# A change to a kernel

A Trainium2 kernel in raw Bass. Each change is traced through the code before it is run; then its result is given, and at the end why.

## The inputs

From the reference program:

~~~python
D_MODEL = 1024
BATCH = 1
SEQ = 256
DEPTH = 1
DEC_BATCH = 1
DEC_SEQ = 512
PAST_LEN = 128
GRID_W = 64
N_MEM = 256
ATT_HEADS = 8
ATT_KV_HEADS = 2
HEAD_DIM = 64
ATT_WIDTH = ATT_HEADS * HEAD_DIM
KV_WIDTH = ATT_KV_HEADS * HEAD_DIM
Q_BLOCK = 128
ROPE_THETA = 10000.0
ROPE_AXIS_DIM = HEAD_DIM // 2
CONV_WIDTH = D_MODEL - ATT_WIDTH
CONV_KSIZE = 31
MIX_WIDTH = ATT_WIDTH + CONV_WIDTH
IN_WIDTH = ATT_WIDTH + 2 * KV_WIDTH + 2 * CONV_WIDTH
MEM_HEADS = 4
MEM_HEAD_DIM = D_MODEL // MEM_HEADS
N_GROUPS = 4
EXPERTS_PER_GROUP = 8
N_EXPERTS = N_GROUPS * EXPERTS_PER_GROUP
TOP_K = 2
D_EXPERT = 256
LN_EPS = 1e-5
RMS_EPS = 1e-6
DEEPNORM_ALPHA = (2.0 * DEPTH) ** 0.25
DEEPNORM_BETA = (8.0 * DEPTH) ** -0.25
kernel_name = 'hybrid_bidir_encoder_gqa_conformer_hmoe'
~~~

The reference program's inputs, by name, type and shape:

~~~text
x_prompt: float32 [1, 256, 1024]
x_sample: float32 [1, 512, 1024]
mem_prompt: float32 [1, 256, 1024]
mem_sample: float32 [1, 256, 1024]
ln_in_g: float32 [1024]
ln_in_b: float32 [1024]
ln_mem_g: float32 [1024]
ln_mem_b: float32 [1024]
w_in: float32 [1, 1024, 1792]
q_norm_g: float32 [1, 64]
k_norm_g: float32 [1, 64]
conv_w: float32 [1, 31, 512]
conv_b: float32 [1, 512]
conv_ln_g: float32 [1, 512]
conv_ln_b: float32 [1, 512]
w_mix_out: float32 [1, 1024, 1024]
ln1_g: float32 [1, 1024]
ln1_b: float32 [1, 1024]
w_cq: float32 [1, 1024, 1024]
w_ck: float32 [1, 1024, 1024]
w_cv: float32 [1, 1024, 1024]
w_co: float32 [1, 1024, 1024]
ln2_g: float32 [1, 1024]
ln2_b: float32 [1, 1024]
w_router_g: float32 [1, 1024, 4]
b_router_g: float32 [1, 4]
w_router_e: float32 [1, 4, 1024, 8]
b_router_e: float32 [1, 4, 8]
w_e_gate: float32 [1, 32, 1024, 256]
w_e_up: float32 [1, 32, 1024, 256]
w_e_down: float32 [1, 32, 256, 1024]
ln3_g: float32 [1, 1024]
ln3_b: float32 [1, 1024]
~~~

## The kernel

This version passes the check below. Parts that the changes do not touch are left out, as marked.

~~~python
from contextlib import ExitStack
import concourse.bass as bass
from concourse import mybir
F32 = mybir.dt.float32
I32 = mybir.dt.int32
U32 = mybir.dt.uint32
ALU = mybir.AluOpType
ACT = mybir.ActivationFunctionType
AX = mybir.AxisListType
P = 128
D = 1024
KC = D // P
SEQS = ((0, 256), (256, 512))
T = sum(n for _, n in SEQS)
NT = T // P
# ... lines 16 to 22 left out
UW = T + 4 * PAD
# ... lines 24 to 29 left out
NE = GROUPS * EPG
# ... lines 31 to 35 left out
BLOCKS = T // C
# ... lines 37 to 75 left out
def expert_blocks():
# ... lines 77 to 88 left out
    assert pos == NE and sorted(ranks) == list(range(NE - FIXED))
# ... lines 90 to 102 left out
def plan_banks():
    place, used, turn = {}, [0] * 8, {}
    def take(kind, key):
        banks = {"mm": (0, 1, 2, 3), "tr": (4, 5), "pv": (6, 7)}[kind]
        b = banks[turn.get(kind, 0) % len(banks)]
        turn[kind] = turn.get(kind, 0) + 1
        place[key] = (b, used[b])
        used[b] += 1
    for i in range(NT):
        for j in range(2):
            take("tr", ("hT", 0, i, j))
    take("tr", "cpar")
    for i in range(MT):
        for j in range(2):
            take("tr", ("mT", i, j))
    for c in range(CC):
        for s in range(2):
            take("mm", ("a", c, s))
            take("mm", ("g", c, s))
    for what, i in QKV_ORDER:
        take("mm", (what, i))
    turn["mm"] += turn["mm"] % 2
    for key in ("qT", "kT"):
        turn["tr"] += turn["tr"] % 2
    def qk(i):
        take("tr", ("qT", i))
        take("tr", ("kT", i))
    qk(0)
    qk(1)
    for k in range(STEPS + 3):
        if k < STEPS:
            take("mm", ("sS", 2 * k))
            take("mm", ("sS", 2 * k + 1))
        if 2 <= k < STEPS + 2:
            take("tr", ("sT", 2 * k - 4))
            take("tr", ("sT", 2 * k - 3))
        if k >= 4 and k % 2 == 0:
            take("pv", ("sO", (k - 4) // 2))
        for i in QKT_AT.get(k, ()):
            qk(i)
        if CK_AT.get(k, 1) % 2 == 0:
            take("pv", ("ck", CK_AT[k] // 2))
        for what, at in (("mean", MEAN_AT), ("var", VAR_AT)):
            if k == at:
                take("mm", (what, 0))
                take("mm", (what, 1))
    for i in range(NT):
        for j in range(2):
            take("mm", ("mix", i, j))
    for i in range(MT):
        for j in range(2):
            take("tr", ("hT", 1, i, j))
    for i in range(MT):
        for j in range(2):
            take("mm", ("cv", i, j))
    for i in range(MT, NT):
        for j in range(2):
            take("tr", ("hT", 1, i, j))
    for c in range(KC):
        for s in range(2):
            take("mm", ("cq", c, s))
    for u in range(len(CROSS)):
        take("mm", ("xS", u))
        take("tr", ("xT", u))
    for n in range(CROSS[-1][0] + 1):
        for j in range(2):
            take("pv", ("xO", n, j))
    for i in range(NT + 1):
        for j in range(2):
            if i < NT:
                take("mm", ("co", i, j))
        for j in range(2):
            if i >= 1:
                take("tr", ("hT", 2, i - 1, j))
    take("pv", "route")
# ... lines 178 to 186 stand in the diff
def encoder(nc, x, mem, w_slabs, lnp, rope_cos, rope_sin, q_gain, k_gain, cpar_dram, w_router, b_router,
            w_gate, w_up, w_down, y):
    place, bank_uses = plan_banks()
    slab_names = [n for n, _ in w_slabs]
    h2_dram = nc.dram_tensor("h2_rows", [T, D], F32).ap()
    pair_dram = nc.dram_tensor("pair_rows", [2 * T, D], F32).ap()
    table_dram = nc.dram_tensor("slot_table", [T * NE, 2], I32).ap()
    with ExitStack() as ctx:
        def sb(name, shape, dt=F32):
            return ctx.enter_context(nc.sbuf_tensor(name, shape, dt))
        def sem(name):
            return ctx.enter_context(nc.semaphore(name))
        ps = ctx.enter_context(nc.psum_tensor("ps", [P, 8, 512], F32))
        hres = sb("hres", [P, NT, D])
        hT = sb("hT", [P, KC * T])
        cat = sb("cat", [P, KC * T])
        early = sb("early", [P, 8192])
        scr = sb("scr", [P, 6144])
        ring = sb("ring", [P, 3, SLOT])
        gb = sb("gb", [P, 2, D])
        memx = sb("memx", [P, 2 * D])
        hTv = hT[:, :].rearrange("p (k t) -> p k t", k=KC)
        catv = cat[:, :].rearrange("p (k t) -> p k t", k=KC)
        upad = early[:, 0:CC * UW].rearrange("p (c t) -> p c t", c=CC)
        o = CC * UW
        qT = early[:, o:o + PAIRS * T].rearrange("p (c t) -> p c t", c=PAIRS)
        o += PAIRS * T
        kT = early[:, o:o + T]
        o += T
        vtok = early[:, o:o + NT * P].rearrange("p (i c) -> p i c", i=NT)
        assert o + NT * P <= 8192
        vm = early[:, 4096:8192].rearrange("p (i c) -> p i c", i=MT)
        gb1 = early[:, 0:2 * D].rearrange("p (a d) -> p a d", a=2)
        sig = scr[:, 0:2 * T].rearrange("p (c t) -> p c t", c=2)
        gbf = gb[:, :, :].rearrange("p a d -> p (a d)")
        mT = [a.rearrange("p (k t) -> p k t", k=4) for a in (gbf, scr[:, 2 * T:2 * T + 2048])]
        o = 2 * T + 2048
        mgb = scr[:, o:o + 2 * D].rearrange("p (a d) -> p a d", a=2)
        cos_raw = scr[:, o + 2 * D:o + 2 * D + 128].rearrange("p (i d) -> p i d", i=4)
        sin_raw = scr[:, o + 2 * D + 128:o + 2 * D + 256].rearrange("p (i d) -> p i d", i=4)
# ... lines 227 to 232 left out
        acc = cat[:, KC * T - CC * AW:KC * T].rearrange("p (c t) -> p c t", c=CC)
        convsq = early[:, 0:CC * T].rearrange("p (c t) -> p c t", c=CC)
        normed = convsq
        cstd = memx[:, 0:T]
# ... lines 237 to 256 left out
        before = sb("before", [P, P])
# ... lines 258 to 275 left out
        tvals = sb("tvals", [P, NT, 2, 2], I32)
        slots = sb("slots", [P, 2, NT], U32)
        tabs = sb("tabs", [P, 4, 2 * NE], U32)
        tab = sb("tab", [P, BLOCKS * NE * 2 + 2], I32)
        tinit = tab[:, 0:T * NE // P * 2]
# ... lines 281 to 315 left out
        capr = rv(NE, of="late")
        slotf, belowf = rv(NT, of="late"), rv(NT, of="late")
        cnt, keyc, rnk, capc, excess, blocksc, base = (rv(1, of="late") for _ in range(7))
# ... lines 319 to 323 left out
        tokf, pairf = rv(NT, of="fixed"), rv(NT, of="fixed")
# ... lines 325 to 349 left out
        h2_stored, route_exp, route_const, route_dve = sem("h2_stored"), sem("route_exp"), sem("route_const"), sem("route_dve")
        table_init, slots_ready, table_done, tab_in = sem("table_init"), sem("slots_ready"), sem("table_done"), sem("tab_in")
# ... lines 352 to 361 left out
        order_ready, ranked, scratch_done = sem("order_ready"), sem("ranked"), sem("scratch_done")
        hot_ready, tabs_done = sem("hot_ready"), sem("tabs_done")
# ... lines 364 to 367 left out
        def full(eng, key):
            b, n = place[key]
            eng.wait_ge(bank_full[b], n + 1)
            return ps[:, b, :]
        def was_read(eng, key):
            b, n = place[key]
# ... lines 374 to 376 left out
        def free(key):
            return bank_free[place[key][0]]
# ... lines 379 to 382 left out
        LN_X = list(range(NT))
# ... lines 384 to 391 left out
        def _(sp):
# ... lines 393 to 437 left out
            sp.dma_start(table_dram.rearrange("(p n) t -> p (n t)", p=P), tinit[:, :]).then_inc(table_init, 16)
# ... lines 439 to 452 left out
            def load_gu(b, e):
                for off, w in ((0, w_gate), (2048, w_up)):
                    sp.dma_start(wgu[b][:, off:off + 2048],
                                 w[bass.ds(e, 1)].rearrange("e (p k) f -> p (e k f)", p=P)).then_inc(wgu_in[b], 16)
            def load_d(b, e):
                sp.dma_start(wd[b], w_down[bass.ds(e, 1)].rearrange("e (p k) f -> p (e k f)", p=P)).then_inc(wd_in[b], 16)
# ... lines 459 to 477 left out
            sp.wait_ge(scratch_done, 1)
            load_gu(5, 5)
            sp.wait_ge(order_ready, 1)
# ... lines 481 to 489 left out
            sp.wait_ge(table_done, 16 * 2 * NT)
            sp.dma_start(tab[:, 0:BLOCKS * NE * 2].rearrange("p (b c) -> p b c", b=BLOCKS),
                         table_dram.rearrange("(b p e) t -> p b (e t)", p=P, b=BLOCKS)).then_inc(tab_in, 16)
            n_over = sp.value_load(ctl[0:1, 0:1], min_val=0, max_val=LIST)
            with sp.Fori(0, LIST // 2) as i:
                with sp.If(2 * i < n_over):
                    for b in range(2):
                        e = sp.value_load(ctl[0:1, bass.ds(1 + 2 * i + b, 1)], min_val=0, max_val=NE - 1)
# ... lines 498 to 501 left out
            for i in range(NT):
                for k in range(2):
                    n, r = 2 * i + k, k * T + i * P
# ... lines 505 to 517 left out
        def gb_wait(eng, n):
            if n in LN_M:
                eng.wait_ge(mgb_in, 32)
            elif n in LN_1:
# ... lines 522 to 524 left out
        def pool_coef(pool, n, link):
# ... lines 526 to 528 left out
            elif n >= 2:
# ... lines 530 to 571 left out
        def _(pool):
# ... lines 573 to 584 left out
            g.affine_select(out=ident[:, :], in_=ident[:, :], compare_op=ALU.not_equal, fill=1.0, base=0,
                            pattern=[[-1, P]], channel_multiplier=1).then_inc(const_pool, 1)
            g.affine_select(out=before[:, :], in_=ones[:, :], compare_op=ALU.is_gt, fill=0.0, base=0,
# ... lines 588 to 590 left out
            g.iota(tvals[:, :, :, 0], pattern=[[P, NT], [0, 2]], base=0, channel_multiplier=1).then_inc(const_pool, 1)
            g.iota(tvals[:, :, :, 1], pattern=[[P, NT], [T, 2]], base=0, channel_multiplier=1).then_inc(const_pool, 1)
            pool.wait_ge(const_pool, 8)
            link(g.iota(tab[:, BLOCKS * NE * 2:], pattern=[[0, 2]], base=BIG, channel_multiplier=0))
            g.iota(tinit[:, :], pattern=[[0, T * NE // P * 2]], base=BIG, channel_multiplier=0).then_inc(const_ready, 1)
# ... lines 596 to 633 left out
            for a, st in ((desc, (-1, EPG, EPG)), (eiota, (1, NE, 0)), (thr, (C, BLOCKS, 0)),
                          (bcol, (NE, BLOCKS, -BLOCKS * NE)), (riota[1], (1, P, 0)), (riota[2], (1, P, P)),
                          (krow, (-1, NE, NE - 1))):
                g.iota(a, pattern=[[st[0], st[1]]], base=st[2], channel_multiplier=0,
                       allow_small_or_imprecise_dtypes=True).then_inc(route_const, 1)
            g.iota(riotaD.rearrange("p (h r) -> p h r", h=2), pattern=[[0, 2], [1, P // 2]], base=0, channel_multiplier=0,
                   allow_small_or_imprecise_dtypes=True).then_inc(route_const, 1)
            g.iota(jb, pattern=[[-1, BLOCKS], [1, LIST]], base=0, channel_multiplier=0,
                   allow_small_or_imprecise_dtypes=True).then_inc(route_const, 1)
            g.iota(ecol, pattern=[[0, 1]], base=0, channel_multiplier=1,
                   allow_small_or_imprecise_dtypes=True).then_inc(route_const, 1)
            g.iota(kcol, pattern=[[0, 1]], base=NE - 1, channel_multiplier=-1,
                   allow_small_or_imprecise_dtypes=True).then_inc(route_const, 1)
            for a, row0 in ((tokf, 0), (pairf, T)):
                g.iota(a, pattern=[[P, NT]], base=row0 - BIG, channel_multiplier=1,
# ... lines 649 to 655 left out
            norms(LN_2, lag=0)
            last_token, last_pair = pool.to_reg(T - 1), pool.to_reg(2 * T - 1)
            def row_index(j, k, dst, signal):
                kind, x, y = EXPERT_BLOCKS[j]
                if kind == "pair":
                    e, f = expert(x), expert(y)
                    g.tensor_tensor(dst[:, :], tabs[:, 0, bass.ds(NE * k + e, 1)], tabs[:, 1, bass.ds(NE * k + f, 1)],
                                    ALU.add).then_inc(signal, 1)
                else:
                    e = expert(x)
                    g.tensor_copy(dst[:, :], tabs[:, 2 + y, bass.ds(NE * k + e, 1)]).then_inc(signal, 1)
                pool.wait_ge(signal, j + 1)
                pool.sem_inc(index_seen, 1)
            def expert(n):
                if n < FIXED:
                    return n
                c = 1 + 2 * LIST + RANK_AT[n - FIXED]
                return pool.value_load(ctl[0:1, c:c + 1], min_val=0, max_val=NE - 1)
            def rows_to(b):
                g.indirect_dma_start(xg[b], None, h2_dram, bass.IndirectOffsetOnAxis(ap=gidx[b][:, :], axis=0),
                                     bounds_check=last_token, oob_is_err=False).then_inc(rows_in[b], 16)
            def rows_from(b):
                g.indirect_dma_start(pair_dram, bass.IndirectOffsetOnAxis(ap=sidx[b][:, :], axis=0), yo[b], None,
                                     bounds_check=last_pair, oob_is_err=False).then_inc(rows_out[b], 16)
            def gather(j):
                if j >= 2:
                    pool.wait_ge(rowsT_full, j - 1)
                row_index(j, 0, gidx[j % 2], gidx_ready)
                rows_to(j % 2)
            def scatter(j):
                if j >= 2:
                    pool.wait_ge(rows_out[j % 2], 16 * (j // 2))
                row_index(j, 1, sidx[j % 2], sidx_ready)
                pool.wait_ge(yo_a, j + 1)
                pool.wait_ge(yo_d, j + 1)
                rows_from(j % 2)
            def col(c):
                return tab[:, bass.ds(2 * c, 1)], tab[:, bass.ds(2 * c + 1, 1)]
            pool.wait_ge(h2_stored, 16 * NT)
            pool.wait_ge(tabs_done, 1)
# ... lines 696 to 716 stand in the diff
            for b in range(2):
                pool.wait_ge(rows_out[b], 16 * (NSB // 2))
            n_over = pool.value_load(ctl[0:1, 0:1], min_val=0, max_val=LIST)
            with pool.If(n_over > 0):
                with pool.Fori(0, LIST // 2) as i:
                    with pool.If(2 * i < n_over):
                        cs = [pool.value_load(ctl[0:1, bass.ds(1 + LIST + 2 * i + b, 1)], min_val=0,
                                              max_val=BLOCKS * NE) for b in range(2)]
                        for b in range(2):
                            pool.wait_ge(rowsT_full, NSB + 2 * i)
                            g.tensor_copy(gidx[b][:, :], col(cs[b])[0]).then_inc(gidx_ready, 1)
                            pool.wait_ge(gidx_ready, NSB + 2 * i + b + 1)
                            pool.sem_inc(index_seen, 1)
                            rows_to(b)
                        for b in range(2):
                            g.tensor_copy(sidx[b][:, :], col(cs[b])[1]).then_inc(sidx_ready, 1)
                            pool.wait_ge(sidx_ready, NSB + 2 * i + b + 1)
                            pool.wait_ge(yo_a, NSB + 2 * i + b + 1)
                            pool.wait_ge(yo_d, NSB + 2 * i + b + 1)
                            pool.sem_inc(index_seen, 1)
                            rows_from(b)
                        for b in range(2):
                            pool.wait_ge(rows_out[b], 16 * (NSB // 2 + 1 + i))
            pool.sem_inc(prow_used, 1)
            norms(LN_3)
        @block.scalar
        def _(act):
            a = nc.scalar
            def transposed_out(key, dst, n=4):
                bank = full(act, key)
                a.activation(dst, bank[:, 0:n * P].rearrange("p (k t) -> p k t", k=n), ACT.Copy)
            act.wait_ge(const_ready, 1)
            def rows_T(layer, i):
                for j in range(2):
                    key = ("hT", layer, i, j)
                    bank = full(act, key)
                    dst = (catv if layer == 2 else hTv)[:, 4 * j:4 * j + 4, i * P:(i + 1) * P]
                    a.activation(dst, bank.rearrange("p (k t) -> p k t", k=4), ACT.Copy).then_inc(free(key), 1)
            def mem_T(i):
# ... lines 756 to 814 left out
            def exps(kind, units, u0):
# ... lines 816 to 824 left out
                for u, (n, s, h, i, width) in enumerate(units):
# ... lines 826 to 830 left out
                    if u >= 4:
                        full(act, (kind + "T", u - 4))
                    key = (kind + "S", u)
                    a.activation(prob[u % 4][:, 0:width], ps[:, place[key][0], 0:width], ACT.Exp,
# ... lines 835 to 844 left out
            def self_exps(k):
                act.wait_ge(max_ready, k + 1)
                for u in (2 * k, 2 * k + 1):
# ... lines 848 to 851 left out
                    a.activation(sprob[u % 4][:, 0:width], ps[:, place[key][0], 0:width], ACT.Exp,
# ... lines 853 to 922 left out
            act.wait_ge(route_dve, 1)
            a.activation(gex, gex, ACT.Exp).then_inc(route_exp, 1)
            act.wait_ge(route_dve, 2)
            a.activation(ev, ev, ACT.Exp).then_inc(route_exp, 1)
            def block_act_T(j, b):
                act.wait_ge(rowsT_full, j + 1)
                a.activation(xT[b][:, 0:4, :], ps[:, 4, :].rearrange("p (k t) -> p k t", k=4),
                             ACT.Copy).then_inc(rowsT_a, 1)
            def block_act(j, b):
# ... lines 932 to 934 left out
                a.activation(act_g[b], ps[:, b, 0:FE], ACT.Silu).then_inc(silu_done, 1)
            def block_act_out(j, b, uses):
# ... lines 937 to 939 left out
                a.activation(yo[b][:, 0:512], ps[:, 2, :], ACT.Copy).then_inc(yo_a, 1)
# ... lines 941 to 959 left out
        def _(dve):
# ... lines 961 to 966 left out
            for n in LN_X:
# ... lines 968 to 971 left out
                elif n - 2 not in SHORT:
# ... lines 973 to 1044 left out
            def softmax(kind, units, u0):
# ... lines 1046 to 1048 left out
                def turned(u):
                    n, s, h, i, width = units[u]
                    key = (kind + "T", u)
# ... lines 1052 to 1070 left out
            def pair_max(k):
# ... lines 1072 to 1076 left out
                b, c = place[("sS", 2 * k)][0], 2 * (k % 2)
                v.tensor_reduce(nmax[:, c:c + 2], ps[:, b:b + 2, 0:width], AX.X, ALU.max,
# ... lines 1079 to 1092 left out
            for k in range(STEPS + 2):
# ... lines 1094 to 1101 left out
                elif k < 6:
# ... lines 1103 to 1162 left out
            v.tensor_tensor(gex, gl, over(gmx, GROUPS), ALU.subtract).then_inc(route_dve, 1)
# ... lines 1164 to 1169 left out
            v.tensor_tensor(ev, v2, v1, ALU.subtract).then_inc(route_dve, 1)
            v.tensor_tensor(e2, H1, H2, ALU.add).then_inc(route_dve, 1)
            dve.wait_ge(route_dve, 3)
# ... lines 1173 to 1175 left out
            at_expert(both.rearrange("p t (g e) -> p t g e", g=GROUPS), e2).then_inc(route_dve, 1)
            dve.wait_ge(route_dve, 4)
            for i in range(NT):
                last = v.tensor_reduce(upto[:, i, :], both[:, 0:i + 1, :].rearrange("p t e -> p e t"), AX.X, ALU.add)
            last.then_inc(route_dve, 1)
            at_expert(pick[0], H1)
            link(at_expert(pick[1], H2))
            pk = [q.rearrange("p t g e -> p t (g e)") for q in pick]
            for k in range(2):
                for n, rows in enumerate((tokf, (tokf, pairf)[k])):
                    v.tensor_tensor(held[k][:, :, n, :], pk[k], over(rows, NE), ALU.mult)
            bank = full(dve, "rank")
            v.tensor_copy(ranks, bank[:, 0:NT * NE].rearrange("p (t e) -> p t e", t=NT)).then_inc(free("rank"), 1)
            was_read(dve, "rank")
            def spread(m):
                for k in range(2):
                    if m > 0:
                        full(dve, ("firstD", "firstA", "firstB")[m - 1])
                    v.tensor_tensor(hot[k], along(riota[m], P), over(rankf[k], P), ALU.is_equal).then_inc(hot_ready, 1)
            def tabled(m):
                first = full(dve, ("firstD", "firstA", "firstB")[m])
                if m == 0:
                    v.tensor_scalar(tabs[0:64, 0, :], first[0:64, 0:2 * NE], float(BIG), None, ALU.add)
                    v.tensor_scalar(tabs[64:P, 1, :], first[64:P, 0:2 * NE], float(BIG), None,
                                    ALU.add).then_inc(tabs_done, 1)
                    return
                v.tensor_scalar(tabs[:, 1 + m, :], first[:, 0:2 * NE], float(BIG), None, ALU.add).then_inc(tabs_done, 1)
            for k in range(2):
                link(v.tensor_tensor(rkp, ranks, pk[k], ALU.mult))
                link(v.tensor_reduce(rankf[k], rkp, AX.X, ALU.add))
            spread(0)
            bank = full(dve, "count")
            link(v.tensor_copy(cnt[0:NE], bank[0:NE, 0:1]))
            link(v.scalar_tensor_tensor(out=keyc[0:NE], in0=cnt[0:NE], scalar=float(NE), in1=kcol[0:NE],
                                        op0=ALU.mult, op1=ALU.add))
            bank = full(dve, "counts")
            link(v.scalar_tensor_tensor(out=keyr[0:NE], in0=bank[0:NE, 0:NE], scalar=float(NE), in1=krow[0:NE],
                                        op0=ALU.mult, op1=ALU.add))
            tabled(0)
            link(v.tensor_scalar(beats[0:NE], keyr[0:NE], keyc[0:NE], None, ALU.is_gt))
            link(v.tensor_reduce(rnk[0:NE], beats[0:NE], AX.X, ALU.add))
            v.tensor_scalar(at_rank[0:NE], eiota[0:NE], rnk[0:NE], None, ALU.is_equal).then_inc(ranked, 1)
            dve.wait_ge(ranked, 1)
# ... lines 1219 to 1233 stand in the diff
                link(v.scalar_tensor_tensor(out=ranks, in0=ranks, scalar=float(NE), in1=along(eiota, NE),
                                            op0=ALU.mult, op1=ALU.add))
                for k in range(2):
                    link(v.tensor_tensor(rkp, ranks, pk[k], ALU.mult))
                    link(v.tensor_reduce(slotf, rkp, AX.X, ALU.add))
                    link(v.tensor_scalar(belowf, slotf, 0.0, 1.0e5, ALU.is_lt, ALU.mult))
                    link(v.tensor_tensor(slotf, slotf, belowf, ALU.add))
                    v.tensor_copy(slots[:, k, :], slotf).then_inc(slots_ready, 1)
                    dve.wait_ge(slots_ready, k + 1)
                link(v.tensor_tensor(excess[0:NE], cnt[0:NE], capc[0:NE], ALU.subtract))
                link(v.tensor_scalar(more[0:NE], thr[0:NE], excess[0:NE], None, ALU.is_lt))
                v.tensor_reduce(blocksc[0:NE], more[0:NE], AX.X, ALU.add).then_inc(counts_in, 1)
            def late_weights():
                dve.wait_ge(route_exp, 2)
                link(v.tensor_reduce(gsum, gex, AX.X, ALU.add))
                link(v.reciprocal(pgrp, gsum))
                link(v.tensor_scalar(den, ev, 1.0, None, ALU.add))
                link(v.reciprocal(den, den))
                link(v.tensor_tensor(pw[:, 0, :], pgrp, den, ALU.mult))
                link(v.tensor_tensor(pw[:, 1, :], pw[:, 0, :], ev, ALU.mult))
                bank = full(dve, "base")
                link(v.tensor_copy(base[0:NE], bank[0:NE, 0:1]))
                link(v.tensor_scalar(hitm[0:NE], jb[0:NE], base[0:NE], None, ALU.is_equal))
                v.tensor_tensor(hitm[0:NE], hitm[0:NE],
                                more[0:NE].rearrange("p (b a) -> p b a", a=1).to_broadcast([NE, BLOCKS, LIST]),
                                ALU.mult).then_inc(counts_in, 1)
            def late_list():
                bank = full(dve, "list")
                w = BLOCKS * LIST
                link(v.tensor_copy(lst[0:1], bank[0:1, 0:2 * w]))
                le = lst[0:1, 0:w].rearrange("p (b j) -> p j b", j=LIST)
                l1 = lst[0:1, w:2 * w].rearrange("p (b j) -> p b j", j=LIST)
                link(v.tensor_tensor(lstb[0:1].rearrange("p (b j) -> p b j", j=LIST), l1,
                                     bcol[0:1].rearrange("p (b a) -> p b a", a=1).to_broadcast([1, BLOCKS, LIST]),
                                     ALU.mult))
                link(v.tensor_reduce(res[0:1, 0:1], lst[0:1, w:2 * w], AX.X, ALU.add))
                link(v.tensor_reduce(res[0:1, 1:1 + LIST], le, AX.X, ALU.add))
                link(v.tensor_reduce(res[0:1, 1 + LIST:1 + 2 * LIST], lstb[0:1].rearrange("p (b j) -> p j b", j=LIST),
                                     AX.X, ALU.add))
                link(v.scalar_tensor_tensor(out=res[0:1, 1 + LIST:1 + 2 * LIST], in0=res[0:1, 1 + LIST:1 + 2 * LIST],
                                            scalar=float(BLOCKS * NE), in1=res[0:1, 1:1 + LIST],
                                            op0=ALU.add, op1=ALU.add))
                v.tensor_copy(ctl[:, 0:1 + 2 * LIST], res[0:1, :]).then_inc(ctl_ready, 1)
            def block_dve_T(j, b):
                dve.wait_ge(rowsT_full, j + 1)
                v.tensor_copy(xT[b][:, 4:8, :], ps[:, 5, :].rearrange("p (k t) -> p k t", k=4)).then_inc(rowsT_d, 1)
            def block_dve_hT(j, b):
                dve.wait_ge(hidT_full, j + 1)
                v.tensor_copy(hidT[b], ps[:, 6, 0:2 * P].rearrange("p (k t) -> p k t", k=2)).then_inc(hidT_done, 1)
            def block_dve(j, b):
                dve.wait_ge(silu_done, j + 1)
                v.tensor_tensor(hid[b], act_g[b], ps[:, b, FE:2 * FE], ALU.mult).then_inc(hid_ready, 1)
            def block_dve_out(j, b, uses):
                dve.wait_ge(down_full, j + 1)
                if later(uses):
# ... lines 1289 to 1307 stand in the diff
            dve.wait_ge(ctl_ready, 1)
            n_over = dve.value_load(ctl[0:1, 0:1], min_val=0, max_val=LIST)
            with dve.Fori(0, LIST // 2) as i:
                with dve.If(2 * i < n_over):
                    for b in range(2):
                        block_dve_T(NSB + 2 * i + b, b)
                        block_dve(NSB + 2 * i + b, b)
                        block_dve_hT(NSB + 2 * i + b, b)
                        block_dve_out(NSB + 2 * i + b, b, NSB // 2 + i)
            def add_choice(k, c):
                dve.wait_ge(prow_in[2 * k + c], 16)
                if c == 1:
                    dve.wait_ge(summed, 2 * k + 1)
                v.scalar_tensor_tensor(out=hres[:, k, :], in0=prow[2 * k + c], scalar=pw[:, c, k:k + 1],
                                       in1=hres[:, k, :], op0=ALU.mult, op1=ALU.add).then_inc(summed, 1)
            dve.wait_ge(scaled, NT)
            add_choice(0, 0)
            for k, n in enumerate(LN_3):
                add_choice(k, 1)
                if k + 1 < NT:
                    add_choice(k + 1, 0)
                dve.wait_ge(summed, 2 * k + 2)
                dve_stats(dve, n, link)
                if k >= 2:
                    dve_bias(dve, LN_3[k - 2], link)
            for n in LN_3[-2:]:
                dve_bias(dve, n, link)
        @block.tensor
        def _(pe):
            t = nc.tensor
            def claim(key):
                b, n = place[key]
                if n:
                    pe.wait_ge(bank_free[b], n)
                return ps[:, b, :]
            def done(key, last):
                last.then_inc(bank_full[place[key][0]], 1)
            def slab(name):
                n = slab_names.index(name)
                pe.wait_ge(slab_in[n % 3], 16 * sum(3 if slab_names[m] in ("mix0", "mix1") else 1
# ... lines 1348 to 1350 left out
            def product(key, out_of, lhs, rhs):
                bank = claim(key)
# ... lines 1353 to 1355 left out
            def rows_T(layer, i, rows, n):
                pe.wait_ge(ln_done, n + 1)
                for j in range(2):
                    key = ("mT", i, j) if layer == "m" else ("hT", layer, i, j)
                    bank = claim(key)
# ... lines 1361 to 1381 left out
            bank = claim("cpar")
# ... lines 1383 to 1400 left out
            def qk_T(i):
                pe.wait_ge(rot_ready, i + 1)
                bank = claim(("qT", i))
# ... lines 1404 to 1406 left out
                bank = claim(("kT", i))
# ... lines 1408 to 1415 left out
            def attention(kind, units, u0):
                def scores(u):
                    n, s, h, i, width = units[u]
                    bank = claim((kind + "S", u))
# ... lines 1420 to 1424 left out
                def turn(u):
                    width = units[u][4]
                    bank = claim((kind + "T", u))
# ... lines 1428 to 1430 left out
                    done((kind + "T", u), last)
                def values(n):
# ... lines 1433 to 1435 left out
                    for u in us[-2:]:
                        was_read(pe, (kind + "T", u))
                    for j in range(2):
                        key = (kind + "O", n, j)
                        claim(key)
                        b = place[key][0]
                        for k in range(width // P):
                            out = ps[:, b, 0:length]
# ... lines 1444 to 1461 left out
            def self_scores(k):
                for u in (2 * k, 2 * k + 1):
                    n, s, h, i, width = SELF[u]
                    bank = claim(("sS", u))
# ... lines 1466 to 1469 left out
            def self_turn(k):
                for u in (2 * k, 2 * k + 1):
                    width = SELF[u][4]
                    bank = claim(("sT", u))
# ... lines 1474 to 1477 left out
            def self_values(g):
# ... lines 1479 to 1482 left out
                bank = claim(("sO", g))
# ... lines 1484 to 1489 left out
            def memory_keys(n):
                c, half = divmod(n, 2)
                bank = claim(("ck", c)) if half == 0 else ps[:, place[("ck", c)][0], :]
# ... lines 1493 to 1498 left out
            def channel_mean(what):
                for s, (t0, length) in enumerate(SEQS):
# ... lines 1501 to 1506 left out
                    bank = claim((what, s))
# ... lines 1508 to 1555 left out
                was_read(pe, ("hT", 1, NT - 1, j))
            for c in range(KC):
                w = slab(f"cq{c // 4}")
                for s, (t0, length) in enumerate(SEQS):
                    last = product(("cq", c, s), lambda k: k[:, 0:length], lambda k: w[:, k, c % 4 * P:(c % 4 + 1) * P],
                                   lambda k: hTv[:, k, t0:t0 + length])
                    done(("cq", c, s), last)
            for s in range(2):
                was_read(pe, ("cq", KC - 1, s))
            attention("x", CROSS, len(SELF))
            wo = [slab("co0"), slab("co1")]
            for j in range(2):
                was_read(pe, ("xO", CROSS[-1][0], j))
            def route(i):
                for j in range(2):
                    was_read(pe, ("hT", 2, i, j))
                for k in range(KC):
                    last = t.matmul(logits[:, i * NR:(i + 1) * NR], catv[:, k, i * P:(i + 1) * P], wr[:, k, :],
                                    start=(k == 0), stop=(k == KC - 1))
                return last
            pe.wait_ge(small_in, 32)
            logits = claim("route")
            for i in range(NT + 1):
                if i < NT:
                    for j in range(2):
                        last = product(("co", i, j), lambda k: k, lambda k: hTv[:, k, i * P:(i + 1) * P],
                                       lambda k: wo[j][:, k, :])
                        done(("co", i, j), last)
                if i >= 1:
                    rows_T(2, i - 1, hres[:, i - 1, :], LN_2[i - 1])
                if 2 <= i < NT:
                    route(i - 2)
                if i == NT - 1:
                    route(i - 1)
            done("route", route(NT - 1))
            pe.wait_ge(route_dve, 5)
            bank = claim("rank")
            t.matmul(bank[:, 0:NT * NE], before[:, :], both.rearrange("p t e -> p (t e)"), start=True, stop=False)
            last = t.matmul(bank[:, NE:NT * NE], ones[:, :], upto[:, 0:NT - 1, :].rearrange("p t e -> p (t e)"),
                            start=False, stop=True)
# ... lines 1596 to 1602 stand in the diff
                        last = t.matmul(bank[:, 0:2 * NE], hot[k][:, i, :],
                                        held[k][:, i, :, :].rearrange("p a e -> p (a e)"),
                                        start=(k == 0 and i == 0), stop=(k == 1 and i == NT - 1))
                done(key, last)
            bank = claim("count")
            last = t.matmul(bank[0:NE, 0:1], upto[:, NT - 1, :], ones[:, 0:1], start=True, stop=True)
            done("count", last)
            bank = claim("counts")
            last = t.matmul(bank[0:NE, 0:NE], ones[:, 0:NE], upto[:, NT - 1, :], start=True, stop=True)
            done("counts", last)
            first(0)
            pe.wait_ge(ranked, 1)
            bank = claim("order")
            last = t.matmul(bank[0:1, 0:NE], ecol[0:NE], at_rank[0:NE], start=True, stop=True)
            done("order", last)
            pe.wait_ge(ranked, 2)
# ... lines 1619 to 1626 stand in the diff
                done("base", last)
            def late_list():
                pe.wait_ge(counts_in, 2)
                w = BLOCKS * LIST
                hits = hitm[0:NE].rearrange("p b j -> p (b j)")
                t.matmul(ps[0:1, 7, 0:w], ecol[0:NE], hits, start=True, stop=True)
                last = t.matmul(ps[0:1, 7, w:2 * w], ones[0:NE, 0:1], hits, start=True, stop=True)
                done("list", last)
            def block_T(j, b, uses):
                pe.wait_ge(rows_in[b], 16 * (uses + 1))
                if not isinstance(j, int) or j >= 1:
                    pe.wait_ge(rowsT_a, j)
                    pe.wait_ge(rowsT_d, j)
                for c in range(KC):
                    last = t.transpose(ps[:, 4 + c // 4, c % 4 * P:(c % 4 + 1) * P], xg[b][:, c:D:KC],
                                       ident[:, :])
                last.then_inc(rowsT_full, 1)
            def gu_out(h0, h1, b):
                return ps[h0:h1, b, :].rearrange("p (m f) -> p m f", m=2)
            def gu_of(slot, k):
                return wgu[slot].rearrange("p (m k f) -> p m k f", m=2, k=KC)[:, :, k, :]
            def block_gu(j):
                b = j % 2
                pe.wait_ge(rowsT_a, j + 1)
                pe.wait_ge(rowsT_d, j + 1)
                for n in experts_of(j):
                    pe.wait_ge(wgu_in[n % GU_SLOTS], 32 * (n // GU_SLOTS + 1))
                if j >= 2:
                    pe.wait_ge(hid_ready, j - 1)
                for k in range(KC):
                    if EXPERT_BLOCKS[j][0] == "pair":
                        for h, n in enumerate(experts_of(j)):
                            last = t.matmul(gu_out(64 * h, 64 * h + 64, b), xT[b][:, k, 64 * h:64 * h + 64],
                                            gu_of(n % GU_SLOTS, k), start=(k == 0), stop=(k == KC - 1))
                    else:
                        last = t.matmul(gu_out(0, P, b), xT[b][:, k, :], gu_of(EXPERT_BLOCKS[j][1] % GU_SLOTS, k),
                                        start=(k == 0), stop=(k == KC - 1))
                last.then_inc(gu_full, 1)
            def block_hT(j, b):
                pe.wait_ge(hid_ready, j + 1)
                if not isinstance(j, int) or j >= 1:
                    pe.wait_ge(hidT_done, j)
                for k in range(2):
                    last = t.transpose(ps[:, 6, k * P:(k + 1) * P], hid[b][:, k:FE:2], ident[:, :])
                last.then_inc(hidT_full, 1)
            def block_down(j):
                b = j % 2
                pe.wait_ge(hidT_done, j + 1)
                for n in experts_of(j):
                    pe.wait_ge(wd_in[n % D_SLOTS], 16 * (n // D_SLOTS + 1))
                if j >= 1:
                    pe.wait_ge(yo_a, j)
                    pe.wait_ge(yo_d, j)
                pair = EXPERT_BLOCKS[j][0] == "pair"
                for n in range(2):
                    for k in range(2):
                        for h, x in enumerate(experts_of(j)):
                            w = wd[x % D_SLOTS].rearrange("p (k f) -> p k f", k=2)
                            h0, h1 = (64 * h, 64 * h + 64) if pair else (0, P)
                            last = t.matmul(ps[h0:h1, 2 + n, :], hidT[b][:, k, h0:h1], w[:, k, n * 512:(n + 1) * 512],
# ... lines 1687 to 1703 stand in the diff
            pe.wait_ge(ctl_ready, 1)
            n_over = pe.value_load(ctl[0:1, 0:1], min_val=0, max_val=LIST)
            with pe.Fori(0, LIST // 2) as i:
                with pe.If(2 * i < n_over):
                    for b in range(2):
                        j = NSB + 2 * i + b
                        block_T(j, b, NSB // 2 + i)
                        pe.wait_ge(rowsT_a, j + 1)
                        pe.wait_ge(rowsT_d, j + 1)
                        pe.wait_ge(wgu_in[b], 32 * (len(range(b, NE, GU_SLOTS)) + i + 1))
                        for k in range(KC):
                            last = t.matmul(gu_out(0, P, b), xT[b][:, k, :], gu_of(b, k), start=(k == 0),
                                            stop=(k == KC - 1))
                        last.then_inc(gu_full, 1)
                        block_hT(j, b)
                        pe.wait_ge(hidT_done, j + 1)
                        pe.wait_ge(wd_in[b], 16 * (len(range(b, NE, D_SLOTS)) + i + 1))
                        pe.wait_ge(yo_a, j)
                        pe.wait_ge(yo_d, j)
                        w = wd[b].rearrange("p (k f) -> p k f", k=2)
                        for n in range(2):
                            for k in range(2):
                                last = t.matmul(ps[:, 2 + n, :], hidT[b][:, k, :], w[:, k, n * 512:(n + 1) * 512],
                                                start=(k == 0), stop=(k == 1))
                        last.then_inc(down_full, 1)
def rope_tables():
    import numpy as np
    n = max(length for _, length in SEQS)
    t = np.arange(n)
    freq = (np.float32(10000.0) ** (-np.arange(0, 32, 2, dtype=np.float32) / np.float32(32))).astype(np.float32)
    ang = np.concatenate([(t // 64).astype(np.float32)[:, None] * freq,
                          (t % 64).astype(np.float32)[:, None] * freq], -1)
    return np.cos(ang).astype(np.float32), np.sin(ang).astype(np.float32)
def kernel(**inputs):
    import numpy as np
    import concourse.bacc as bacc
    from concourse.bass_utils import run_bass_kernel_spmd
    a = {k: np.asarray(v) for k, v in inputs.items()}
    cos, sin = rope_tables()
    arrays = {
# ... lines 1744 to 1759 left out
    y = nc.dram_tensor("y", (T, D), F32, kind="ExternalOutput").ap()
# ... lines 1761 to 1767 left out
~~~

## The check

Each version is built for the chip and then run in the instruction-level simulator with its race detector on. The run must end, and the outputs must be finite and agree with the reference within bounds. A version can fail by a data race, a semaphore race, a deadlock, NaN or inf, wrong values, a read of memory that it has not written, or a refusal by the build. The simulator fills memory that was never written with NaN and refuses most reads of bytes that still belong to an earlier tile.

## Change 1, to the kernel above

~~~diff
--- before.py
+++ after.py
@@ -178,9 +178,7 @@
     for key in ("rank", "count", "counts", "order", "caps"):
         take("mm", key)
     take("tr", "firstD")
-    for key in ("firstA", "firstB"):
-        take("pv", key)
-    for key in ("base", "list"):
+    for key in ("firstA", "firstB", "base", "list"):
         place[key] = (7, used[7])
         used[7] += 1
     return place, used
@@ -696,21 +694,23 @@
             full(pool, ("co", NT - 1, 1))
             gather(0)
             gather(1)
-            pool.wait_ge(tabs_done, 3)
-            pool.wait_ge(order_ready, 1)
             for m in range(NSB):
+                if m == 1:
+                    pool.wait_ge(order_ready, 1)
+                if m in (1, 2):
+                    pool.wait_ge(tabs_done, m + 1)
                 if m + 2 < NSB:
                     gather(m + 2)
                 if m >= 1:
                     scatter(m - 1)
-                if m == 2:
+                if m == 3:
                     pool.wait_ge(table_init, 16)
+                    pool.wait_ge(slots_ready, 2)
+                if 3 <= m < 3 + NT:
                     for k in range(2):
-                        pool.wait_ge(slots_ready, k + 1)
-                        for i in range(NT):
-                            g.indirect_dma_start(table_dram, bass.IndirectOffsetOnAxis(ap=slots[:, k, i:i + 1], axis=0),
-                                                 tvals[:, i, k, :], None, bounds_check=T * NE - 1,
-                                                 oob_is_err=False).then_inc(table_done, 16)
+                        g.indirect_dma_start(table_dram, bass.IndirectOffsetOnAxis(ap=slots[:, k, m - 3:m - 2], axis=0),
+                                             tvals[:, m - 3, k, :], None, bounds_check=T * NE - 1,
+                                             oob_is_err=False).then_inc(table_done, 16)
             scatter(NSB - 1)
             pool.wait_ge(ctl_ready, 1)
             pool.wait_ge(tab_in, 16)
@@ -1219,15 +1219,10 @@
             link(v.tensor_tensor(atcap[0:NE], at_rank[0:NE], caprank[0:NE], ALU.mult))
             link(v.tensor_reduce(capc[0:NE], atcap[0:NE], AX.X, ALU.add))
             v.tensor_scalar(capB[0:NE], ones[0:NE], capc[0:NE], None, ALU.mult).then_inc(ranked, 1)
-            spread(1)
             bank = full(dve, "order")
             v.tensor_copy(ctl[:, 1 + 2 * LIST:1 + 2 * LIST + NE], bank[0:1, 0:NE]).then_inc(order_ready, 1)
             bank = full(dve, "caps")
-            v.tensor_copy(capr, bank[:, 0:NE])
-            tabled(1)
-            spread(2)
-            tabled(2)
-            v.tensor_copy(belowf, tokf).then_inc(scratch_done, 1)
+            v.tensor_copy(capr, bank[:, 0:NE]).then_inc(route_dve, 1)
             def late_slots():
                 dve.wait_ge(scratch_done, 1)
                 link(v.tensor_tensor(ranks, ranks, along(capr, NE), ALU.subtract))
@@ -1289,19 +1284,26 @@
                     dve.wait_ge(rows_out[b], 16 * uses)
                 v.tensor_copy(yo[b][:, 512:1024], ps[:, 3, :]).then_inc(yo_d, 1)
             block_dve_T(0, 0)
+            spread(1)
             for m in range(NSB):
                 if m >= 1:
                     block_dve_hT(m - 1, (m - 1) % 2)
                 block_dve(m, m % 2)
+                if m < 2:
+                    tabled(m + 1)
+                    if m == 0:
+                        spread(2)
+                    else:
+                        v.tensor_copy(belowf, tokf).then_inc(scratch_done, 1)
                 if m + 1 < NSB:
                     block_dve_T(m + 1, (m + 1) % 2)
                 if m >= 1:
                     block_dve_out(m - 1, (m - 1) % 2, (m - 1) // 2)
-                if m == 0:
+                if m == 1:
                     late_slots()
-                elif m == 1:
+                elif m == 2:
                     late_weights()
-                elif m == 2:
+                elif m == 3:
                     late_list()
             block_dve_hT(NSB - 1, (NSB - 1) % 2)
             block_dve_out(NSB - 1, (NSB - 1) % 2, (NSB - 1) // 2)
@@ -1596,7 +1598,11 @@
             done("rank", last)
             def first(m):
                 key = ("firstD", "firstA", "firstB")[m]
-                bank = claim(key)
+                if m < 2:
+                    bank = claim(key)
+                else:
+                    pe.wait_ge(tabs_done, 2)
+                    bank = ps[:, place[key][0], :]
                 for k in range(2):
                     pe.wait_ge(hot_ready, 2 * m + k + 1)
                     for i in range(NT):
@@ -1619,8 +1625,6 @@
             bank = claim("caps")
             last = t.matmul(bank[:, 0:NE], capB[0:NE], ident[0:NE, 0:NE], start=True, stop=True)
             done("caps", last)
-            first(1)
-            first(2)
             def late_base():
                 pe.wait_ge(counts_in, 1)
                 last = t.matmul(ps[0:NE, 7, 0:1], before[0:NE, 0:NE], blocksc[0:NE], start=True, stop=True)
@@ -1687,17 +1691,20 @@
                                             start=(k == 0), stop=(k == 1))
                 last.then_inc(down_full, 1)
             block_T(0, 0, 0)
+            pe.wait_ge(route_dve, 6)
             for m in range(NSB):
                 block_gu(m)
+                if m < 2:
+                    first(m + 1)
                 if m >= 1:
                     block_hT(m - 1, (m - 1) % 2)
                 if m + 1 < NSB:
                     block_T(m + 1, (m + 1) % 2, (m + 1) // 2)
                 if m >= 1:
                     block_down(m - 1)
-                if m == 1:
+                if m == 2:
                     late_base()
-                elif m == 2:
+                elif m == 3:
                     late_list()
             block_hT(NSB - 1, (NSB - 1) % 2)
             block_down(NSB - 1)
~~~

### Trace

Step 1. The diff, hunk by hunk.
- `plan_banks`: `firstA` and `firstB` leave the "pv" turn (one bank each of 6 and 7). `firstA`, `firstB`, `base`, `list` now take bank 7 with consecutive counts.
- Pool: the waits `tabs_done, 3` and `order_ready, 1` move into the loop. Table scatters are spread over m = 3 to 3+NT-1.
- DVE tail: `spread(1)`, `tabled(1)`, `spread(2)`, `tabled(2)` and the `scratch_done` signal leave. The `capr` copy increments `route_dve`.
- DVE block loop: `spread(1)` enters just before it, the other pieces at m = 0 and 1. `late_slots`, `late_weights`, `late_list` shift to m = 1, 2, 3.
- PE `first(m)`: m = 2 waits on `tabs_done` 2 instead of a claim.
- PE: `first(1)` and `first(2)` leave the preamble.
- PE loop: `route_dve` 6 is awaited, `first(m + 1)` follows `block_gu(m)` for m < 2, and the late parts shift by one.

Step 2. Bank 7 counts. Let n be `used[7]` before the loop. The four keys get n, n+1, n+2, n+3. `claim("firstA")` waits `bank_free[7]` for n, covering every earlier tenant. `done` increments `bank_full[7]` once per key, and PE issues firstA, firstB, base, list in that order, so `full` waits for n+1 to n+4 match. No free increment is produced by `tabled`, and none is asked for: firstB uses `ps[:, place[key][0], :]` directly.

Step 3. Can firstB overwrite firstA while DVE reads it? `tabled(0)` makes `tabs_done` 1 and `tabled(1)` makes it 2, on the instruction that reads firstA. `pe.wait_ge(tabs_done, 2)` closes it. Base writes bank 7 after `counts_in` 1. Its producer is in `late_slots`, behind `dve.wait_ge(scratch_done, 1)`, whose increment follows `tabled(2)`; DVE is a strict FIFO. A linked chain also lies between. List waits `counts_in` 2, incremented after `full(dve, "base")` and its copy. Bank 7 is ordered.

Step 4. The removed claim of bank 6. Previously either firstA or firstB waited for the old tenant of bank 6. Now hidT writes `ps[:, 6, ...]` from `block_hT(0)`. Who last read bank 6? "pv" alternates, so the last two xO keys cover banks 6 and 7, and PE ran `was_read(pe, ("xO", CROSS[-1][0], j))` for both. If `route` lies in 6, its logits feed the chain that ends in `route_dve` 5, which PE awaited before rank. The exact logit reads are left out; the printed `gl`, `v1`, `v2` are consumed before `route_dve` 2. No printed line leaves a later logits read.

Step 5. Banks 0 to 3 for gate/up and down. The five mm keys rank, count, counts, order, caps visit all four banks, with caps back on rank's bank, freed by `free("rank")`. Count, counts, order and caps have no free. `block_gu(0)` writes bank 0, so DVE must have read caps; the later gate/up and down write banks 1 to 3, so DVE must have read the others too. The increments of `route_dve` are 1 (gex), 2 (ev), 3 (e2), 4 (both), 5 (upto), 6 (`capr`); printed waits 3, 4 and 5 agree. The `capr` copy follows the reads of count, counts and order on the same queue. `pe.wait_ge(route_dve, 6)` replaces the order that `hot_ready` 6 used to imply.

Step 6. Banks 4 and 5. `block_T(0)` waits `rows_in[0]`; that gather follows `pool.wait_ge(tabs_done, 1)`, so firstD was read. The other tr bank was covered by `was_read(pe, ("hT", 2, i, j))` over both j.

Step 7. The hot buffers. `spread(1)` waits `full` of firstD before overwriting hot, and `spread(2)` waits `full` of firstA. `first(1)` waits `hot_ready` 3 and 4; `first(2)` waits 5 and 6. Both directions are closed. Do hot or held share bytes with xT, hid, act_g or hidT, now written earlier relative to firsts 1 and 2? Their allocation is left out. The printed guard, `sp.wait_ge(scratch_done, 1)` before `load_gu(5, 5)`, associates the scratch with weight slot 5, and it still follows `tabled(2)`.

Step 8. Deadlock trace.
- PE: T0, route_dve 6, gu0, first1, T1; gu1, first2, hT0, T2, down0; gu2, hT1, T3, down1, base; gu3, and so on to list.
- DVE: T0, spread1; block_dve(0), tabled1, spread2, T1; hT0, block_dve(1), tabled2, scratch, T2, out0, slots; hT1, block_dve(2), T3, out1, weights; list at m = 3.
- `first(1)` needs spread1, whose predecessor T0 needs only PE's T0. `first(2)` needs spread2, issued before DVE's T1, which gu1 already needed. DVE's hT0 needs PE's hT0, after first2, whose inputs are ready. `base` needs late_slots, after out0, after down0. Each edge points backward.

Step 9. Could gu1 need slot 5 before `scratch_done`? `scratch_done` now follows block_dve(1), hence gu1. Gathers 0 and 1 ran in the passing code with only `tabs_done` 1, so blocks 0 and 1 are pairs. `expert_blocks` is left out; the slot loaded last before ranking is 5, and two pairs in sequence use 0 to 3. No printed line puts 5 in block 1.

Step 10. Pool, first trips. At m = 0 `gather(2)` runs with `tabs_done` 1 and no `order_ready`. That is right if block 2 is a fixed pair, since pairs read only `tabs[:, 0]` and `tabs[:, 1]`, and `expert(n)` returns n for n < FIXED. `load_gu(5, 5)` stands before `sp.wait_ge(order_ready, 1)`, which indicates six fixed experts and a third fixed pair. At m = 1 `order_ready` and `tabs_done` 2 precede gather(3), which may read `tabs[:, 2]`. At m = 2 `tabs_done` 3 precedes gather(4). Each scatter(j) follows gather(j), so its table is already present. The block list itself is unseen.

Step 11. Table scatters. At m = 3, after `table_init` 16 and `slots_ready` 2, column 0 goes for both k; at m = 5 column 2; at m = 8 column 5. That is 12 DMAs, 192 increments, equal to `16 * 2 * NT`. NSB must be at least 9; 32 experts with at most two in a block give at least 16. `slots_ready` reaches 2 in DVE's m = 1, which needs no pool work past gather(2). SP awaits `table_done` before the `tab` load, and pool awaits `tab_in` only after the loop. Destinations are disjoint slots or dropped out of bounds, as `(slots[:, k, i:i + 1])` gave before.

Step 12. Late temporaries. `capr`, `ranks` and `pk` now live one block longer. `late_slots` still follows scratch and `route_dve` chains. Their backing region is left out; no printed writer reuses it. Matmuls of `first` write PSUM fp32 within 64 columns, and the `capr` copy gains only a semaphore, so legality does not change.

Step 13. Weighing. No printed line gives a fault. The riskiest new access is firstB in bank 7 over firstA, closed by `pe.wait_ge(tabs_done, 2)`; next is gate/up over caps, closed by `pe.wait_ge(route_dve, 6)`. Remaining risk sits in the unseen block list and buffer aliases. The version is expected to pass.

Verdict before the run: it passes the check (chance of passing: 80 in 100).

### Result

The version passed the check. It also gave the right result on a Trainium2 chip.

## Why change 1 passed

A near version deadlocked:

~~~text
DeadlockException: Deadlock detected!
simulate(): machine quiescent with 19 timeline(s) still parked — deadlock:
  core 0 I-143: parked on SemWait { wait: SyncWait { sync_type: semaphore, id: 195, ant_name: Some("scratch_done"), wait_mode: sem_ge_imm, wait_value: Some(1), wait_reg: None }, receive_overhead_ns: 0 }
  core 0 I-1531: parked on SemWait { wait: SyncWait { sync_type: semaphore, id: 189, ant_name: Some("yo_a"), wait_mode: sem_ge_imm, wait_value: Some(1), wait_reg: None }, receive_overhead_ns: 8 }
[cut]
~~~

From that version to this one:

~~~diff
--- before.py
+++ after.py
@@ -1599,5 +1599,9 @@
             def first(m):
                 key = ("firstD", "firstA", "firstB")[m]
-                bank = claim(key)
+                if m < 2:
+                    bank = claim(key)
+                else:
+                    pe.wait_ge(tabs_done, 2)
+                    bank = ps[:, place[key][0], :]
                 for k in range(2):
                     pe.wait_ge(hot_ready, 2 * m + k + 1)
~~~

The tight spot is bank 7. `firstA` and `firstB` now hold consecutive uses of it, n and n+1, yet `tabled(m)` increments only `tabs_done`, never `bank_free`. PE therefore takes the bank for `firstB` with `pe.wait_ge(tabs_done, 2)`. `tabled(1)` raises `tabs_done` to 2 on the instruction that reads `firstA`. That line both orders the overwrite and can be met.

The near version called `claim(key)` for `firstB`, so PE waited for `bank_free[7]` to reach n+1. By `claim("firstA")` it had reached n, and nothing printed adds one for `firstA`. PE stops in `first(2)` after `block_gu(1)`. DVE stops in `block_dve_hT(0, 0)` at m = 1, since PE issues `block_hT(0, 0)` only after `first(2)`; it never reaches `tabled(2)` or the `scratch_done` increment, which fits I-143 parked on `scratch_done` ≥ 1 (likely SP before `load_gu(5, 5)`). PE never issues `block_down(0)`, so `yo_a` stays 0, which fits I-1531 (likely Pool in `scatter(0)`). The printed part of the message does not show the PE wait itself.

In the kernel before the change the two keys took banks 6 and 7, so neither claim needed the other's free. The rule comes from the code: `claim` counts one free per earlier tenant of the bank.

The trace in hindsight. The forecast was right. Steps 2 and 3 decided it: step 2 notes that `tabled` produces no free and that `firstB` asks for none, step 3 names `pe.wait_ge(tabs_done, 2)`. Recounted: `bank_full[7]` waits n+1 to n+4, `route_dve` 6 at the `capr` copy, 12 table DMAs for 192 increments, columns 0 to 5 at m = 3 to 8. Step 8 follows both engine orders correctly but omits the `tabs_done` 2 edge of `first(2)`, which also points backward. Steps 9 and 10 guess at the unseen block list, and steps 4, 7 and 12 rest partly on left-out reads and allocations; the pass settles these doubts for the simulator, and the chip run gave the right result.

To carry over. When a change places two uses that had separate PSUM banks into one counted bank, check that the first use's reader increments that bank's free semaphore; if it does not, the second must wait on another signal that shows this read done, such as the one that its reader does give.
